# Squared-ReLU MLP: one step routine for every hidden block, a new order of the first weight loads, and new PSUM seeding of the final output rows

A Trainium2 kernel in Tile, reviewed for correctness before it was run.

## The reference

~~~python
import jax, jax.numpy as jnp
from jax import lax
import numpy as np
D_MODEL = 1024
BATCH = 1
SEQ = 512
DEPTH = 2
N_MIXERS = 2
N_MLA = (DEPTH + 1) // 2
N_GLA = DEPTH // 2
MLA_HEADS = 8
QK_NOPE = 128
QK_ROPE = 64
V_HEAD = 128
Q_LORA = 384
KV_LORA = 256
ROPE_THETA = 10000.0
Q_BLOCK = 128
GLA_HEADS = 4
GLA_DK = D_MODEL // 2
GLA_DV = D_MODEL
GLA_HEAD_K = GLA_DK // GLA_HEADS
GLA_HEAD_V = GLA_DV // GLA_HEADS
GATE_RANK = 16
GATE_NORMALIZER = 16.0
CHUNK = 64
D_FF = 4 * D_MODEL
EPS = 1e-6
kernel_name = "hybrid_mla_gla_sqrelu_trunk"
def rms_norm(x, gain):
    xf = x.astype(jnp.float32)
    y = xf * lax.rsqrt(jnp.mean(xf * xf, axis=-1, keepdims=True) + EPS)
    return (y * gain.astype(jnp.float32)).astype(x.dtype)
def rope_tables(positions):
    inv_freq = 1.0 / (ROPE_THETA ** (jnp.arange(0, QK_ROPE, 2, dtype=jnp.float32) / QK_ROPE))
    ang = positions.astype(jnp.float32)[..., None] * inv_freq
    return jnp.cos(ang), jnp.sin(ang)
def apply_rope(t, cos, sin):
    tf = t.astype(jnp.float32)
    half = QK_ROPE // 2
    t1, t2 = tf[..., :half], tf[..., half:]
    out = jnp.concatenate([t1 * cos - t2 * sin, t2 * cos + t1 * sin], axis=-1)
    return out.astype(t.dtype)
def mla_mixer(xn, positions, w_in, q_norm, w_uq, kv_norm, w_ukv, w_o):
    B, S, _ = xn.shape
    h = xn @ w_in
    c_q = h[..., :Q_LORA]
    c_kv = h[..., Q_LORA:Q_LORA + KV_LORA]
    k_rope = h[..., Q_LORA + KV_LORA:]
    q = (rms_norm(c_q, q_norm) @ w_uq).reshape(B, S, MLA_HEADS, QK_NOPE + QK_ROPE)
    kv = (rms_norm(c_kv, kv_norm) @ w_ukv).reshape(B, S, MLA_HEADS, QK_NOPE + V_HEAD)
    q_nope, q_rope = q[..., :QK_NOPE], q[..., QK_NOPE:]
    k_nope, v = kv[..., :QK_NOPE], kv[..., QK_NOPE:]
    cos, sin = rope_tables(positions)
    q_rope = apply_rope(q_rope, cos[:, :, None, :], sin[:, :, None, :])
    k_rope = apply_rope(k_rope, cos, sin)
    scale = (QK_NOPE + QK_ROPE) ** -0.5
    n_blocks = S // Q_BLOCK
    qn_b = q_nope.reshape(B, n_blocks, Q_BLOCK, MLA_HEADS, QK_NOPE).transpose(1, 0, 2, 3, 4)
    qr_b = q_rope.reshape(B, n_blocks, Q_BLOCK, MLA_HEADS, QK_ROPE).transpose(1, 0, 2, 3, 4)
    key_idx = jnp.arange(S)
    def attend_block(args):
        qn, qr, blk = args
        s = (jnp.einsum('bqhd,bkhd->bhqk', qn, k_nope).astype(jnp.float32)
             + jnp.einsum('bqhd,bkd->bhqk', qr, k_rope).astype(jnp.float32)) * scale
        q_idx = blk * Q_BLOCK + jnp.arange(Q_BLOCK)
        mask = key_idx[None, :] <= q_idx[:, None]
        s = jnp.where(mask, s, -jnp.inf)
        p = jax.nn.softmax(s, axis=-1).astype(v.dtype)
        return jnp.einsum('bhqk,bkhd->bqhd', p, v)
    o = lax.map(attend_block, (qn_b, qr_b, jnp.arange(n_blocks)))
    o = o.transpose(1, 0, 2, 3, 4).reshape(B, S, MLA_HEADS * V_HEAD)
    return o @ w_o
def gla_mixer(xn, w_in, w_gk_up, b_gk, g_norm, w_o):
    B, S, _ = xn.shape
    h = xn @ w_in
    q = h[..., :GLA_DK]
    k = h[..., GLA_DK:2 * GLA_DK]
    v = h[..., 2 * GLA_DK:2 * GLA_DK + GLA_DV]
    g = h[..., 2 * GLA_DK + GLA_DV:2 * GLA_DK + 2 * GLA_DV]
    a = h[..., 2 * GLA_DK + 2 * GLA_DV:]
    gk = jax.nn.log_sigmoid((a @ w_gk_up + b_gk).astype(jnp.float32)) / GATE_NORMALIZER
    nc = S // CHUNK
    def to_chunks(t, d):
        return t.astype(jnp.float32).reshape(B, nc, CHUNK, GLA_HEADS, d).transpose(1, 0, 3, 2, 4)
    qc = to_chunks(q, GLA_HEAD_K) * (GLA_HEAD_K ** -0.5)
    kc = to_chunks(k, GLA_HEAD_K)
    vc = to_chunks(v, GLA_HEAD_V)
    bc = jnp.cumsum(to_chunks(gk, GLA_HEAD_K), axis=3)
    causal = jnp.tril(jnp.ones((CHUNK, CHUNK), dtype=bool))
    def step(state, inp):
        q_, k_, v_, b_ = inp
        o_inter = jnp.einsum('bhcd,bhde->bhce', q_ * jnp.exp(b_), state)
        diff = b_[:, :, :, None, :] - b_[:, :, None, :, :]
        decay = jnp.exp(jnp.where(causal[:, :, None], diff, -jnp.inf))
        attn = jnp.einsum('bhtd,bhsd,bhtsd->bhts', q_, k_, decay)
        o_intra = jnp.einsum('bhts,bhse->bhte', attn, v_)
        b_last = b_[:, :, -1:, :]
        new_state = (state * jnp.exp(b_last[:, :, 0, :, None])
                     + jnp.einsum('bhsd,bhse->bhde', k_ * jnp.exp(b_last - b_), v_))
        return new_state, o_inter + o_intra
    state0 = jnp.zeros((B, GLA_HEADS, GLA_HEAD_K, GLA_HEAD_V), jnp.float32)
    _, o = lax.scan(step, state0, (qc, kc, vc, bc))
    o = o.transpose(1, 0, 3, 2, 4).reshape(B, S, GLA_HEADS, GLA_HEAD_V)
    o = rms_norm(o, g_norm)
    o = o * jax.nn.silu(g.astype(jnp.float32)).reshape(B, S, GLA_HEADS, GLA_HEAD_V)
    return o.reshape(B, S, GLA_DV).astype(xn.dtype) @ w_o
def sq_relu_mlp(xn, w_up, w_down):
    hid = jnp.square(jax.nn.relu(xn @ w_up))
    return hid @ w_down
def setup_inputs(seed: int = 0) -> dict:
    key = jax.random.key(seed)
    ks = jax.random.split(key, 20)
    def w(k, n, fan_in, fan_out):
        return jax.random.normal(k, (n, fan_in, fan_out), jnp.float32) * (fan_in ** -0.5)
    def gain(k, shape):
        return 1.0 + 0.01 * jax.random.normal(k, shape, jnp.float32)
    x = jax.random.normal(ks[0], (BATCH, SEQ, D_MODEL), jnp.float32)
    positions = jnp.broadcast_to(jnp.arange(SEQ, dtype=jnp.int32), (BATCH, SEQ))
    gla_in_width = 2 * GLA_DK + 2 * GLA_DV + GATE_RANK
    return {
        "x": x,
        "positions": positions,
        "norm_mix": gain(ks[1], (DEPTH, D_MODEL)),
        "norm_mlp": gain(ks[2], (DEPTH, D_MODEL)),
        "mla_w_in": w(ks[3], N_MLA, D_MODEL, Q_LORA + KV_LORA + QK_ROPE),
        "mla_q_norm": gain(ks[4], (N_MLA, Q_LORA)),
        "mla_w_uq": w(ks[5], N_MLA, Q_LORA, MLA_HEADS * (QK_NOPE + QK_ROPE)),
        "mla_kv_norm": gain(ks[6], (N_MLA, KV_LORA)),
        "mla_w_ukv": w(ks[7], N_MLA, KV_LORA, MLA_HEADS * (QK_NOPE + V_HEAD)),
        "mla_w_o": w(ks[8], N_MLA, MLA_HEADS * V_HEAD, D_MODEL),
        "gla_w_in": w(ks[9], N_GLA, D_MODEL, gla_in_width),
        "gla_w_gk_up": w(ks[10], N_GLA, GATE_RANK, GLA_DK),
        "gla_b_gk": 0.1 * jax.random.normal(ks[11], (N_GLA, GLA_DK), jnp.float32),
        "gla_g_norm": gain(ks[12], (N_GLA, GLA_HEAD_V)),
        "gla_w_o": w(ks[13], N_GLA, GLA_DV, D_MODEL),
        "mlp_w_up": w(ks[14], DEPTH, D_MODEL, D_FF),
        "mlp_w_down": w(ks[15], DEPTH, D_FF, D_MODEL),
        "final_norm": gain(ks[16], (D_MODEL,)),
    }
def reference(x, positions, norm_mix, norm_mlp, mla_w_in, mla_q_norm, mla_w_uq, mla_kv_norm,
              mla_w_ukv, mla_w_o, gla_w_in, gla_w_gk_up, gla_b_gk, gla_g_norm, gla_w_o,
              mlp_w_up, mlp_w_down, final_norm):
    for i in range(DEPTH):
        xn = rms_norm(x, norm_mix[i])
        j = i // N_MIXERS
        if i % N_MIXERS == 0:
            mix = mla_mixer(xn, positions, mla_w_in[j], mla_q_norm[j], mla_w_uq[j],
                            mla_kv_norm[j], mla_w_ukv[j], mla_w_o[j])
        else:
            mix = gla_mixer(xn, gla_w_in[j], gla_w_gk_up[j], gla_b_gk[j], gla_g_norm[j], gla_w_o[j])
        x = x + mix.astype(x.dtype)
        x = x + sq_relu_mlp(rms_norm(x, norm_mlp[i]), mlp_w_up[i], mlp_w_down[i]).astype(x.dtype)
    return rms_norm(x, final_norm)
_drawn_inputs = setup_inputs
def setup_inputs(seed=0):
    import zlib
    import numpy as np
    out = dict(_drawn_inputs(seed))
    spreads = {}
    factors = {'norm_mix': 6.273,
     'norm_mlp': 4.299,
     'mla_q_norm': 8.0,
     'mla_kv_norm': 8.0,
     'gla_b_gk': 2.922,
     'gla_g_norm': 8.0,
     'final_norm': 5.697}
    for name, (base, spread) in spreads.items():
        noise = np.random.default_rng([zlib.crc32(name.encode()), seed]).standard_normal(out[name].shape)
        drawn = base * np.exp(spread * noise) if base else spread * noise
        out[name] = __import__('jax').numpy.asarray(drawn.astype(out[name].dtype))
    for name, factor in factors.items():
        out[name] = (out[name] * factor).astype(out[name].dtype)
    return out
~~~

## The kernel before

This version passed the check below.

Parts that the change does not touch are left out, as marked.

~~~python
from contextlib import ExitStack, nullcontext
from fractions import Fraction
import numpy as np
import concourse.bass as bass
import concourse.tile as tile
from concourse import mybir
from concourse._compat import with_exitstack
from concourse.masks import make_identity
F32 = mybir.dt.float32
F32R = mybir.dt.float32r
BF16 = mybir.dt.bfloat16
I32 = mybir.dt.int32
AF = mybir.ActivationFunctionType
ALU = mybir.AluOpType
AX = mybir.AxisListType
P = 128
D = 1024
S = 512
NT = S // P
ND = D // P
FF = 4096
FB = 512
TH = S // 2
MH = 8
NOPE = 128
ROPE = 64
VD = 128
QL = 384
KL = 256
GH = 4
DK = 512
HV = 256
RANK = 16
EPS = 1e-6
PACE = 1.27
Q_PART = 0.75
SCALE = (Q_PART / (NOPE + ROPE)) ** 0.5
GSCALE = 1.0 / 16.0
NEG = -1.0e30
MAGIC = 12582912.0
GAINS = ["norm_mix", "norm_mlp", "mla_q_norm", "mla_kv_norm", "gla_b_gk", "final_norm", "gla_g_norm"]
GAIN_COL = {"mix": 0, "mlp": 16, "qn": 32, "kvn": 35, "bgk": 37, "fin": 41, "gn": 49}
N_GAIN = 51
@with_exitstack
def trunk_kernel(ctx: ExitStack, tc: tile.TileContext, t_in: dict, out: bass.AP):
    nc = tc.nc
    PE, ACT, DVE, POOL, SP = nc.tensor, nc.scalar, nc.vector, nc.gpsimd, nc.sync
    const = ctx.enter_context(tc.tile_pool(name="const", bufs=1))
    sb = ctx.enter_context(tc.tile_pool(name="sb", bufs=1))
# ... lines 50 to 53 left out
    BANKS = {False: {"a": 2, "b": 3, "c": 3}, True: {"b": 3, "c": 1}, "quad": {"u": 4}}
    psum = {}
    def psum_layout(paired):
# ... lines 57 to 59 left out
        psum["pool"] = es.enter_context(
            tc.tile_pool(name=uname("psum"), bufs=1, space=bass.MemoryType.PSUM, reuse_waits="tile")
        )
        psum["banks"] = BANKS[paired]
    def bank(tag):
        return psum["pool"].tile([P, 512], F32, tag=f"ps_{tag}", bufs=psum["banks"][tag], name=uname("ps"))
    def two_banks(tag):
        return psum["pool"].tile([P, 1024], F32, tag=f"ps_{tag}", bufs=1, name=uname("ps2"))
    def split_banks(tag):
        t = two_banks(tag)
        return [t[:, :512], t[:, 512:]]
    ctx.callback(lambda: psum["es"].close())
    psum_layout(False)
    def tmp(shape=(P, 512), dt=F32):
        return sb.tile(list(shape), dt, tag="tmp", bufs=6, name=uname("tmp"))
    SLOT_AT, SLOT_AT_FAR, KEEP_AT = 56, 32, 32
    slots = {}
    def slot_layout(at, bufs=16):
# ... lines 78 to 81 left out
        slots["pool"] = es.enter_context(tc.tile_pool(name=uname("slots"), bufs=1, reuse_waits="tile"))
        if at:
            slots["pool"].tile([P, at], F32, tag="gap", name=uname("gap"))
    ctx.callback(lambda: slots["es"].close())
    slot_layout(SLOT_AT)
    def slot(tag):
        return slots["pool"].tile([P, S], F32R, tag=f"set_{tag}", bufs=slots["bufs"], name=uname("set"))
    X_AT = 44
    both_room = []
    def both_parts(i, at=0):
        if not both_room:
            both_room.append(sb.tile([P, 16 * S + 64], F32R, tag="set_A", bufs=1, name="set"))
# ... lines 94 to 115 left out
    ident = const.tile([P, P], F32, name="ident")
# ... lines 117 to 119 left out
    def load(src, a, n):
        raw = sb.tile([P, a, n], F32, tag="wraw", bufs=2, name=uname("wraw"))
        SP.dma_start(raw, src)
        return raw
    W_ROOM, W_AT = 1152, 128
    AT_UP = (124, 60)
    def room_for(tag, a, n, at=W_AT):
        t = sb.tile([P, W_ROOM], F32R, tag=tag, bufs=4, name=uname(tag))
# ... lines 128 to 136 left out
    rk = rope_es.enter_context(tc.tile_pool(name="rope_keep", bufs=1, reuse_waits="tile"))
    gains = const.tile([P, N_GAIN + NT + 32], F32, name="gains")
    pos_i = gains[:, N_GAIN : N_GAIN + NT].bitcast(I32)
    invf = gains[:, N_GAIN + NT :]
    xall = const.tile([P, ND, S], F32, name="xT")
# ... lines 142 to 145 left out
    eps_t = const.tile([P, 1], F32, name="eps_t")
    DVE.memset(eps_t, EPS)
    one_t = const.tile([P, 1], F32, name="one_t")
    DVE.memset(one_t, 1.0)
    ones_r = const.tile([P, P], F32R, name="ones128")
    ones128 = f(ones_r)
    DVE.memset(ones128, 1.0)
    ident_b = rk.tile([P, P], BF16, name="ident_b")
    DVE.tensor_copy(ident_b, ident)
    causal = rk.tile([P, P], BF16, name="causal")
    DVE.memset(causal, 0.0)
    POOL.affine_select(causal, causal, [[-1, P]], ALU.is_ge, NEG, base=0, channel_multiplier=1)
    def inv_tile(n, pool):
        t = pool.tile([P, P], F32R, name=f"inv{n}")
# ... lines 160 to 163 left out
    RB = 32
    row_eps = rk.tile([3 * RB, 1], F32, name="row_eps")
    row_mix = rk.tile([3 * RB, 1], F32, name="row_mix")
# ... lines 167 to 169 left out
    def row_weights(name, r, v):
        t = rk.tile([P, 3 * RB], F32R, name=name)
# ... lines 172 to 194 left out
    class Norm:
# ... lines 196 to 203 left out
        def square(self, src):
            if self.seen == 0:
                self.acc = sb.tile([P, S], F32, tag="acc", bufs=2, name=uname("acc"))
# ... lines 207 to 227 left out
        def finish(self, tag="c"):
# ... lines 229 to 231 left out
            r = sb.tile([P, S], F32, tag="rstd", bufs=2, name=uname("rstd"))
# ... lines 233 to 235 left out
    def sm(n):
        return sb.tile([P, n], F32, tag="sm", bufs=10, name=uname("sm"))
    def small_rstd(ms, n, scale):
# ... lines 239 to 248 left out
        r = sb.tile([P, n], F32, tag="srstd", bufs=4, name=uname("srstd"))
# ... lines 250 to 253 left out
    def rope_turns():
        sh = (P, NT, 32)
        es = ExitStack()
        rp = es.enter_context(tc.tile_pool(name="rope", bufs=1, reuse_waits="tile"))
        def tmp(shape, dt=F32):
            return rp.tile(list(shape), dt, tag="rope", bufs=8, name=uname("rope"))
# ... lines 260 to 293 left out
        r = rk.tile([P, 2, NT, 32], F32, name="rope_turns")
# ... lines 295 to 301 left out
    def rope_tables(r, rx):
        tabs = rk.tile([P, 2, NT, 32], F32, name="rope_tabs")
        tc.keep_in_program_order(ACT.activation(tabs, r, AF.Sin, scale=2.0 * float(np.pi)))
        exp_set()
        tabs_q = rk.tile([P, 2, NT, 32], F32, name="rope_tabs_q")
        DVE.tensor_scalar(tabs_q, tabs, SCALE, None, ALU.mult)
        DVE.tensor_tensor(tabs, tabs, rx.unsqueeze(1).unsqueeze(3).to_broadcast([P, 2, NT, 32]), ALU.mult)
        return tabs[:, 0], tabs[:, 1], tabs_q[:, 0], tabs_q[:, 1]
    def a_type(psum, w, x, start=True, stop=True, cols=slice(None)):
        nk = len(x)
        for k in range(nk):
# ... lines 313 to 321 left out
    def mla(layer, nrm, first, pools):
# ... lines 323 to 325 left out
        X = nrm.out
        (es, keep), (pre, pp) = pools
        keep.tile([P, KEEP_AT], F32, tag="gap", name="gap_keep")
# ... lines 329 to 339 left out
        CKV, CVL, CQ = [], [], []
        def latent_q(psum):
            j = len(CQ)
            hi, lo = (keep.tile([P, S], F32R, tag=f"cq{j}{x}", name=f"cq{j}{x}") for x in "hl")
# ... lines 344 to 351 left out
        KH = ND // 2
        raw = sb.tile([P, ND, 256], F32, tag="wraw", bufs=2, name=uname("wraw"))
# ... lines 354 to 385 left out
        kr = pp.tile([P, S], F32, tag="kr", name="kr")
# ... lines 387 to 398 left out
        rows = sb.tile([3 * RB, S], F32, tag="rstd", bufs=2, name=uname("rstd"))
        rsqrt(rows, means, S, row_eps)
        raw = sb.tile([P, 2, MH, VD], F32, tag="wraw", bufs=2, name="wraw_v")
# ... lines 402 to 404 left out
        V = [[None, None] for _ in range(NT)]
        VP = []
        def evac_v(t, hf, p):
            r = cols[:, t, 0:1]
            if t == NT - 1:
                V[t][hf] = keep.tile([P, 512], F32, tag=f"v{hf}", name=f"v{hf}")
# ... lines 411 to 417 left out
        for t in range(NT):
            tk = slice(t * P, (t + 1) * P)
            for hf in range(2):
# ... lines 421 to 423 left out
                if (t, hf) == (1, 1):
# ... lines 425 to 427 left out
                    cols = rk.tile([P, NT, 3], F32, name="cols")
# ... lines 429 to 436 left out
            if t == 1:
                r_kv = sb.tile([P, S], F32, tag="rstd", bufs=2, name=uname("rstd"))
                for i in range(P // RB):
                    SP.dma_start(r_kv[i * RB : (i + 1) * RB], rows[:RB])
                for j in range(2):
                    y = tmp()
                    DVE.scalar_tensor_tensor(y, pkv[j], gcol("kvn", 2 * layer + j), r_kv, ALU.mult, ALU.mult)
                    hi, lo = (keep.tile([P, S], F32R, tag=f"ckv{j}{x}", name=f"ckv{j}{x}") for x in "hl")
# ... lines 445 to 455 left out
        raw = sb.tile([P, 3, MH, ROPE], F32, tag="wraw", bufs=2, name="wraw_qr")
# ... lines 457 to 472 left out
        def project(h, tag="a"):
            if h % 4 == 0:
                raw = sb.tile([P, 3, 4, NOPE], F32, tag="wraw", bufs=2, name=uname("wraw_qn"))
# ... lines 476 to 478 left out
                raw = sb.tile([P, 2, 4, NOPE], F32, tag="wraw", bufs=2, name=uname("wraw_kn"))
# ... lines 480 to 488 left out
            for name, w, c, X_ in (("q", wn["p"], (h % 2) * P, CQ), ("k", wk["p"], (h % 4) * P, CKV)):
# ... lines 490 to 492 left out
                full = keep.tile([P, P], F32, tag=name + "f", bufs=2, name=uname(name + "f"))
                hi, lo = (keep.tile([P, S - c0], F32R, tag=name + x, bufs=2, name=uname(name + x)) for x in "hl")
# ... lines 495 to 509 left out
        H = ROPE // 2
# ... lines 511 to 529 left out
        KA = keep.tile([P, S], F32R, tag="KA", name="KA")
        KB = keep.tile([P, S], F32R, tag="KB", name="KB")
# ... lines 532 to 536 left out
        HH = MH // 2
        QR = [f(slot("B")).rearrange("p (g h a c) -> p g h a c", g=2, h=HH, a=2) for _ in range(NT)]
        QST = {}
# ... lines 540 to 562 left out
        ap = aes.enter_context(tc.tile_pool(name="mla_attn", bufs=1, reuse_waits="tile"))
        def scores(h, q, k):
# ... lines 565 to 580 left out
            stats = [sb.tile([P, 4], F32, tag="stat", bufs=8, name=uname("stat")) for _ in range(NT)]
# ... lines 582 to 594 left out
            for i in (0, 2, 1, 3):
                st = stats[i]
                e = ap.tile([P, (i + 1) * P], F32, tag=f"pr{i}", bufs=1, name=uname("pr"))
# ... lines 598 to 604 left out
        O = [None] * MH
        def turn(probs):
            PT = []
            for js in ((0,), (1,), (2, 3)):
# ... lines 609 to 617 left out
                hi = ap.tile([P, n], F32R, tag=f"PTh{js[0]}", bufs=1, name=uname("PTh"))
                lo = ap.tile([P, n], F32R, tag=f"PTl{js[0]}", bufs=1, name=uname("PTl"))
# ... lines 620 to 622 left out
                if last:
                    full = ap.tile([P, P], F32, tag="PTf", bufs=1, name=uname("PTf"))
# ... lines 625 to 641 left out
        for h in range(MH):
# ... lines 643 to 653 left out
            PT = turn(probs)
# ... lines 655 to 660 left out
    def out_start(w2d, X, n, tags="aa"):
# ... lines 662 to 674 left out
        return ps_, raws, mms
    def out_proj(w2d, X, nxt, begun=None):
        ps_, raws, rest = begun or out_start(w2d, X, 0)
        rest()
# ... lines 679 to 691 left out
    def mlp(layer, nrm, nxt=None):
        w_up, w_dn = t_in["mlp_w_up"][layer], t_in["mlp_w_down"][layer]
        X = nrm.out
        NB = FF // FB
        KH = ND // 2
        first, second = slice(0, TH), slice(TH, S)
        es = ExitStack()
        fast = es.enter_context(tc.tile_pool(name=f"fast{layer}", bufs=1, reuse_waits="tile"))
        Q = [[[f(slot("B")) for _ in range(2)] for _ in range(2)] for _ in range(2)]
        if nxt:
            parts_tile = slots["pool"].tile([P, 8 * S + 8], F32R, tag="parts", name="hidden_parts")
# ... lines 703 to 707 left out
        s5 = fast.tile([P, 2 * S], F32, tag="sum", name="sum5")
        def laid(t):
            return t.rearrange("p (j t) -> p j t", t=TH) if nxt else t
        if nxt:
# ... lines 712 to 714 left out
        S5 = laid(s5)
        def part_of(total, i):
            return total[:, 2 * i : 2 * i + 2] if nxt else total[:, i * 512 : (i + 1) * 512]
        def comb(i):
            return fast.tile([P, 2 * S], F32, tag=f"comb{i}", bufs=1, name=uname("comb"))
        def by_k(t, n):
            return t.rearrange("p (k n) -> p k n", k=n)
        def by_tile(v):
            return v.rearrange("p (j t) -> p j t", j=2)
        def signed(src, hi, lo, sign):
            ACT.activation(hi, src, AF.Copy, scale=sign)
            DVE.scalar_tensor_tensor(lo, src, sign, f(hi), ALU.mult, ALU.subtract)
        def parts_of_quad(src, sign=1.0):
            hi, lo = parts_room[turn[0] % 4]
            turn[0] += 1
# ... lines 730 to 733 left out
            return hi, lo
        def finish(src, half, th, q):
            r = tmp()
            r_t = nrm.rstd[:, (first, second)[th]].unsqueeze(1).to_broadcast([P, 2, TH])
            DVE.scalar_tensor_tensor(by_tile(r), by_tile(src), 0.0, r_t, ALU.min if half else ALU.max, ALU.mult)
            ACT.activation(q[half][th], r, AF.Square)
        def up_first(q):
            for c in range(2):
# ... lines 742 to 749 left out
                for j in range(2):
                    r = tmp()
                    DVE.scalar_tensor_tensor(r, ps_[j], 0.0, nrm.rstd, ALU.max, ALU.mult)
                    for th in range(2):
                        ACT.activation(q[c][th][:, j * TH : (j + 1) * TH], r[:, th * TH : (th + 1) * TH], AF.Square)
        quad = {}
        def quadrants():
            lead, trail = range(KH), range(KH, ND)
            quad["11"] = [nrm.parts[k][:, :, first] for k in lead]
            quad["21"] = [nrm.parts[k][:, :, first] for k in trail]
            quad["22"] = [nrm.parts[k][:, :, second] for k in trail]
            t1, t2, t3, t4 = (by_k(comb(i), KH) for i in range(2, 6))
            for k in lead:
                g1, g2 = (gcol(nrm.g, nrm.g0 + j) for j in (k, k + KH))
                u, v = xT[k], xT[k + KH]
                ACT.activation(t3[:, k], u[:, second], AF.Copy, scale=g1)
                DVE.scalar_tensor_tensor(t3[:, k], v[:, second], g2, t3[:, k], ALU.mult, ALU.subtract)
                DVE.scalar_tensor_tensor(t2[:, k], u[:, first], g1, t3[:, k], ALU.mult, ALU.add)
                DVE.scalar_tensor_tensor(t4[:, k], v[:, first], g2, t2[:, k], ALU.mult, ALU.subtract)
                DVE.scalar_tensor_tensor(t1[:, k], v[:, second], g2, t2[:, k], ALU.mult, ALU.subtract)
            fast.tile([P, 120 if nxt else 104], F32, tag="gap", name=uname("gap"))
            size = KH * 2 * TH
            room = fast.tile([P, 4 * size + 4], F32R, tag="T", name=uname("T"))
            for i, (name, t, sign) in enumerate((("T2", t2, -1.0), ("T3", t3, 1.0), ("T1", t1, -1.0), ("T4", t4, -1.0))):
                parts = room[:, 4 + i * size : 4 + (i + 1) * size].rearrange("p (k a t) -> p k a t", k=KH, a=2)
                signed(t, parts[:, :, 0], parts[:, :, 1], sign)
                quad[name] = [parts[:, k] for k in lead]
        def residual():
            if nxt:
                ACT.activation(SU, SU, AF.Copy, scale=-1.0)
                DVE.scalar_tensor_tensor(S21, S21, -1.0, SU, ALU.mult, ALU.subtract)
                return
            def turned(tag, c, th):
                p = two_banks(tag)
                for t in range(2):
                    for j in range(4):
                        o = t * 512 + j * P
                        src = xT[4 * c + j][:, th * TH + t * P : th * TH + (t + 1) * P]
                        PE.matmul(p[:, o : o + P], src, ident, start=j == 0, stop=j == 3, is_transpose=True, skip_group_check=True)
                return p
            p, q = turned("d", 0, 0), turned("e", 0, 1)
            ACT.activation(S11, p, AF.Copy)
            ACT.activation(S12, q, AF.Copy)
            p, q = turned("d", 1, 1), turned("e", 1, 0)
            ACT.activation(SU, p, AF.Copy, scale=-1.0)
            DVE.scalar_tensor_tensor(S21, q, -1.0, SU, ALU.mult, ALU.subtract)
        W = {}
        def up_quadrant(b, c, h):
            cs = slice((b + 1) * FB + c * 256, (b + 1) * FB + c * 256 + 256)
            return w_up[h * KH * P : (h + 1) * KH * P, cs].rearrange("(k p) n -> p k n", p=P)
        def down_quadrant(b, c, h):
            ks = slice(b * FB + h * 256, b * FB + h * 256 + 256)
            return w_dn[ks, c * 512 : (c + 1) * 512].rearrange("(k p) n -> p k n", p=P)
        home = {"S1": 0, "dS1": 1, "d11": 4, "d12": 3, "dS3": 2, "d22": 5}
        def fetch(b, name):
            if name in ("A1", "A2"):
# ... lines 806 to 809 left out
                W[name] = t = sb.tile([P, ND, 256], F32, tag="wraw", bufs=2, name=uname("wraw"))
                SP.dma_start(t[:, :KH], up_quadrant(b, 1, 0))
                POOL.dma_start(t[:, :KH], up_quadrant(b, 0, 0), accum_op=ALU.add)
                SP.dma_start(t[:, KH:], up_quadrant(b, 1, 1))
                return None
            q = up_quadrant if name == "S1" else down_quadrant
            W[name] = t = by_k(comb(home[name]), KH if name == "S1" else 2)
            plain, more = {
                "d11": ((0, 0), None), "d12": ((0, 1), None), "d22": ((1, 1), None),
                "S1": ((1, 1), (1, 0)), "dS1": ((1, 1), (1, 0)), "dS3": ((1, 0), (0, 0)),
            }[name]
            first_part = SP.dma_start(t, q(b, *plain))
            if more:
                POOL.dma_start(t, q(b, *more), accum_op=ALU.add)
            return first_part
        def up_product(t, a, q, start):
            w = piece(a, KH, 256, at=AT_UP)
            for j in range(2):
                o = t[:, j * TH : (j + 1) * TH]
                for k in range(KH):
                    wh, wl = cut(w, slice(None), k, slice(j * P, (j + 1) * P))
                    xh, xl = quad[q][k][:, 0], quad[q][k][:, 1]
                    for n, (a_, x_) in enumerate(((wh, xh), (wh, xl), (wl, xh))):
                        PE.matmul(o, a_, x_, start=start and j == 0 and k == 0 and n == 0, stop=k == KH - 1 and n == 2, skip_group_check=True)
        def down_product(t, a, parts, start):
            wh, wl = piece(a, 2, 512, at=AT_UP if nxt else (W_AT, W_AT))
            if nxt:
                xh, xl = parts
                for i in range(2):
                    for n, (w_, x_) in enumerate(((wh, xh), (wl, xh), (wh, xl))):
                        for j in (2 * i, 2 * i + 1):
                            o = t[i][:, j % 2 * TH : (j % 2 + 1) * TH] if isinstance(t, list) else t[:, j * TH : (j + 1) * TH]
                            for k in range(2):
                                ts = slice(k * TH, (k + 1) * TH)
                                opens = start and j % 2 == 0 and k == 0 and n == 0
                                PE.matmul(o, w_[:, k, j * P : (j + 1) * P], x_[:, ts], start=opens, stop=k == 1 and n == 2, skip_group_check=True)
                return
            for tt in range(2):
                o = t[tt] if isinstance(t, list) else t[:, tt * 512 : (tt + 1) * 512]
                for k in range(2):
                    xh, xl = cut(parts, slice(None), slice(k * TH + tt * P, k * TH + (tt + 1) * P))
                    for n, (x_, w_) in enumerate(((xh, wh[:, k]), (xh, wl[:, k]), (xl, wh[:, k]))):
                        PE.matmul(o, x_, w_, start=start and k == 0 and n == 0, stop=k == 1 and n == 2, skip_group_check=True)
        def step(b, q, r, after):
            (q11, q12), (q21, q22) = q
            def begun(src):
                t = two_banks("e")
                ACT.activation(t, src, AF.Copy)
                return t
            def add(total, t):
                DVE.tensor_tensor(total, laid(t), total, ALU.add)
            def onto(tag, total, a, parts, fresh=False):
                t = two_banks(tag)
                if not fresh:
                    ACT.activation(laid(t), total, AF.Copy)
                down_product(t, a, parts, fresh)
                ACT.activation(total, laid(t), AF.Copy)
            A1, A2, s1 = W["A1"], W["A2"], W["S1"]
            a11, a12, s3, a22 = A1[:, :KH], A1[:, KH:], A2[:, :KH], A2[:, KH:]
            d11, d12, ds1, ds3, d22 = (W[n] for n in ("d11", "d12", "dS1", "dS3", "d22"))
            z = bank("u")
            up_product(z, a11, "11", True)
            y = bank("u")
            ACT.activation(y, z, AF.Copy)
            d = two_banks("d")
            down_product(d, d11, parts_of_quad(q11), True)
            e = begun(d)
            up_product(y, a12, "21", False)
            finish(y, 0, 0, r)
            DVE.tensor_tensor(a11, s1, a11, ALU.add)
            down_product(e, d12, parts_of_quad(q21), False)
            add(S11, e)
            DVE.tensor_tensor(d11, ds1, d11, ALU.add)
            DVE.tensor_tensor(q12, q22, q12, ALU.subtract)
            DVE.tensor_tensor(q11, q11, q12, ALU.add)
            part = {"e": e}
            def down_11():
                down_product(d, d11, parts_of_quad(q11, -1.0), False)
                part["e"] = begun(d)
                DVE.tensor_tensor(d12, d11, d12, ALU.add)
                after("d11")
            def up_t2():
                up_product(z, a11, "T2", False)
                u = part["u"] = tmp()
                ACT.activation(u, z, AF.Copy)
                DVE.tensor_tensor(a12, a11, a12, ALU.add)
            def up_t1():
                w = part["w"] = bank("u")
                up_product(w, s1, "T1", True)
                w2 = part["w2"] = bank("u")
                ACT.activation(w2, w, AF.Copy)
                after("S1")
            def down_22():
                e = part["e"]
                down_product(e, d12, parts_of_quad(q22), False)
                add(S12, e)
                after("d12")
            def down_12():
                down_product(d, ds3, parts_of_quad(q12), False)
                add(SU, d)
                after("dS3")
                DVE.tensor_tensor(q22, q22, q11, ALU.subtract)
            def up_22():
                w = part["w"]
                up_product(w, a12, "22", False)
                c = tmp()
                DVE.tensor_tensor(c, w, part["u"], ALU.add)
                finish(c, 0, 1, r)
                after("A1")
            def up_t3():
                up_product(z, s3, "T3", False)
                v = tmp()
                ACT.activation(v, z, AF.Copy)
                c = tmp()
                DVE.tensor_tensor(c, part["w2"], v, ALU.add)
                finish(c, 1, 1, r)
            def down_5():
                onto("e", S5, ds1, parts_of_quad(q22, -1.0), True)
                after("dS1")
                DVE.tensor_tensor(q21, q21, q11, ALU.subtract)
            def down_21():
                onto("d", S21, d22, parts_of_quad(q21, -1.0))
                after("d22")
            def up_t4():
                up_product(z, a22, "T4", False)
                finish(z, 1, 0, r)
                after("A2")
            for product in (up_t2, down_11, up_t1, down_22, up_22, up_t3, down_12, up_t4, down_5, down_21):
                product()
        def step_in_halves(b, q, r, after):
            (q11, q12), (q21, q22) = q
            A1, A2, s1 = W["A1"], W["A2"], W["S1"]
            a11, a12, s3, a22 = A1[:, :KH], A1[:, KH:], A2[:, :KH], A2[:, KH:]
            d11, d12, ds1, ds3, d22 = (W[n] for n in ("d11", "d12", "dS1", "dS3", "d22"))
            def copied(dst, src):
                ACT.activation(dst, src, AF.Copy)
                return dst
            def onto(total, a, parts):
                pair = [bank("u"), bank("u")]
                cols = [part_of(total, i) for i in range(2)]
                for p, c in zip(pair, cols):
                    copied(laid(p), c)
                down_product(pair, a, parts, False)
                for p, c in zip(pair, cols):
                    copied(c, laid(p))
            w, w2, z, y = (bank("u") for _ in range(4))
            up_product(z, a11, "11", True)
            copied(y, z)
            DVE.tensor_tensor(a11, s1, a11, ALU.add)
            up_product(w, s1, "T1", True)
            copied(w2, w)
            after("S1")
            up_product(z, a11, "T2", False)
            u = copied(tmp(), z)
            up_product(y, a12, "21", False)
            finish(y, 0, 0, r)
            DVE.tensor_tensor(a12, a11, a12, ALU.add)
            up_product(z, s3, "T3", False)
            v = copied(tmp(), z)
            c = tmp()
            DVE.tensor_tensor(c, w2, v, ALU.add)
            finish(c, 1, 1, r)
            up_product(w, a12, "22", False)
            c = tmp()
            DVE.tensor_tensor(c, w, u, ALU.add)
            finish(c, 0, 1, r)
            after("A1")
            up_product(z, a22, "T4", False)
            finish(z, 1, 0, r)
            after("A2")
            d = two_banks("d")
            down_product(d, d11, parts_of_quad(q11), True)
            e = copied(two_banks("e"), d)
            DVE.tensor_tensor(d11, ds1, d11, ALU.add)
            DVE.tensor_tensor(q12, q22, q12, ALU.subtract)
            DVE.tensor_tensor(q11, q11, q12, ALU.add)
            p21 = parts_of_quad(q21)
            DVE.tensor_tensor(q21, q21, q11, ALU.subtract)
            onto(S21, d22, parts_of_quad(q21, -1.0))
            after("d22")
            down_product(e, d12, p21, False)
            DVE.tensor_tensor(S11, laid(e), S11, ALU.add)
            down_product(d, d11, parts_of_quad(q11, -1.0), False)
            e = copied(two_banks("e"), d)
            DVE.tensor_tensor(d12, d11, d12, ALU.add)
            after("d11")
            p22 = parts_of_quad(q22)
            DVE.tensor_tensor(q22, q22, q11, ALU.subtract)
            onto(S5, ds1, parts_of_quad(q22, -1.0))
            after("dS1")
            down_product(e, d12, p22, False)
            DVE.tensor_tensor(S12, laid(e), S12, ALU.add)
            after("d12")
            down_product(d, ds3, parts_of_quad(q12), False)
            DVE.tensor_tensor(SU, laid(d), SU, ALU.add)
            after("dS3")
        up_first(Q[0])
        quadrants()
        residual()
        for name in ("S1", "dS1", "d11", "A1", "d12", "dS3", "A2", "d22"):
            fetch(0, name)
        last_raw, last, gain = [], [[], []], []
        def rounded(c):
            for i in range(2):
                raw = last_raw[2 * c + i]
                for k in range(2):
                    parts = both_parts(4 * c + 2 * i + k)
                    split(raw[:, k], parts[:, 0], parts[:, 1])
                    last[c].append((parts[:, 0], parts[:, 1]))
        def down_cols(c):
            return w_dn[(NB - 1) * FB :, c * 512 : (c + 1) * 512].rearrange("(k p) n -> p k n", p=P)
        def before_next(name):
            if name in ("A1", "A2"):
                last_raw.append(load(down_cols(len(last_raw)), 4, 512))
            if name == "dS1":
                DVE.tensor_tensor(S12, S12, S5, ALU.add)
        def at_the_end(name):
            if name in ("d11", "S1", "d12", "dS3"):
                i = len(last_raw)
                t = by_k(comb(home[name]), 2)
                k0 = (NB - 1) * FB + i % 2 * 256
                SP.dma_start(t, w_dn[k0 : k0 + 256, i // 2 * 512 : (i // 2 + 1) * 512].rearrange("(k p) n -> p k n", p=P))
                last_raw.append(t)
            if name == "dS1":
                DVE.tensor_tensor(S12, S12, S5, ALU.add)
                t = comb(home[name])
                SP.dma_start(t, t_in["fin_row"].to_broadcast([P, D]))
                gain.append(t)
                rounded(0)
        for b in range(NB - 1):
            final = b == NB - 2
            def after(name, b=b, final=final):
                if final:
                    return before_next(name) if nxt else at_the_end(name)
                fetch(b + 1, name)
            (step_in_halves if b else step)(b, Q[b % 2], Q[(b + 1) % 2], after)
        q = Q[(NB - 1) % 2]
        if nxt:
            spare = fast.tile([P, 8 * KH * TH + 4], F32R, tag="T", name=uname("T"))[:, 4 : 4 + 2 * S]
            room = [parts_room[(turn[0] + k) % 4] for k in range(3)] + [(spare[:, :S], spare[:, S:])]
            for h, th in ((0, 0), (0, 1), (1, 1), (1, 0)):
                for j in range(2):
                    split(q[h][th][:, j * TH : (j + 1) * TH], *cut(room[2 * h + j], slice(None), (first, second)[th]))
            DVE.scalar_tensor_tensor(S21, S21, -1.0, SU, ALU.mult, ALU.subtract)
            DVE.scalar_tensor_tensor(SU, SU, -1.0, S5, ALU.mult, ALU.subtract)
            for c in range(2):
                if c == 0:
                    ps_ = [bank("u") for _ in range(4)]
                else:
                    e, d = split_banks("e"), split_banks("d")
                    ps_ = [e[0], d[0], e[1], d[1]]
                for j, p in enumerate(ps_):
# ... lines 1062 to 1070 left out
            es.close()
            return
        hid = {}
        loaded = {1: two_banks("e")}
        ACT.activation(loaded[1], S12, AF.Copy)
        for h, th in ((0, 0), (0, 1), (1, 1), (1, 0)):
            hid[h, th] = parts_of_quad(q[h][th])
        DVE.tensor_tensor(S21, S21, SU, ALU.add)
        DVE.tensor_tensor(SU, SU, S5, ALU.add)
        rounded(1)
        gain = gain[0]
        DVE.tensor_scalar(gain, gain, -0.5, None, ALU.mult)
        stats = [sm(3) for _ in range(NT)]
        rows = {}
        for c in range(2):
            for th in (1, 0):
                total = (S11, S12, S21, SU)[2 * c + th]
                if c == 0:
                    if th not in loaded:
                        loaded[th] = two_banks("d")
                        ACT.activation(loaded[th], total, AF.Copy)
                    o = loaded[th]
                for i in range(2):
                    cs = slice(i * 512, (i + 1) * 512)
                    if c:
                        o = bank("u")
                        ACT.activation(o, total[:, cs], AF.Copy, scale=-1.0)
                    rows[2 * th + i, c] = total[:, cs], o if c else o[:, cs]
        def row(t, c):
            y, o = rows[t, c]
            for k in range(4):
                x = cut(hid[k // 2, t // 2], slice(None), slice(k % 2 * TH + t % 2 * P, k % 2 * TH + (t % 2 + 1) * P))
                w = last[c][k]
                for n, (a, b_) in enumerate(((x[0], w[0]), (x[0], w[1]), (x[1], w[0]))):
                    PE.matmul(o, a, b_, start=False, stop=k == 3 and n == 2, skip_group_check=True)
            stat = stats[t]
            sq = tmp()
            ACT.activation(sq, o, AF.Square, accum_out=stat[:, c : c + 1])
            part = stat[:, 2:3]
            if c == 0:
                DVE.tensor_tensor(y, o, gain[:, c * 512 : (c + 1) * 512], ALU.mult)
                DVE.tensor_scalar(part, stat[:, 0:1], 1.0 / D, EPS, ALU.mult, ALU.add)
                return
            l, y0, e, z, r = sm(1), sm(1), sm(1), sm(1), sm(1)
            act_e(l, stat[:, 1:2], AF.Ln, bias=part, scale=1.0 / D)
            act_e(y0, l, AF.Exp, scale=-0.5)
            DVE.scalar_tensor_tensor(e, stat[:, 1:2], 1.0 / D, part, ALU.mult, ALU.add)
            DVE.scalar_tensor_tensor(z, e, y0, y0, ALU.mult, ALU.mult)
            DVE.scalar_tensor_tensor(r, z, -3.0, y0, ALU.add, ALU.mult)
            out_t = out[t * P : (t + 1) * P]
            y_0 = rows[t, 0][0]
            DVE.scalar_tensor_tensor(y, o, r, gain[:, 512:], ALU.mult, ALU.mult)
            SP.dma_start(out_t[:, 512:], y)
            ACT.activation(y_0, y_0, AF.Copy, scale=r)
            ACT.dma_start(out_t[:, :512], y_0)
        for c in range(2):
            for t in (2, 3, 0, 1):
                row(t, c)
        es.close()
    def gla(layer, nrm, vtag, ytag):
# ... lines 1131 to 1133 left out
        X = nrm.out
        es = ExitStack()
        gp = es.enter_context(tc.tile_pool(name="gla", bufs=1, reuse_waits="tile"))
# ... lines 1137 to 1160 left out
        G = {}
        def g_done(hf):
            G[hf] = gp.tile([P, NT, 2, HV], F32, tag="g", bufs=1, name=f"g{hf}")
            def done(t, p):
                s = G[hf][:, t]
                with tc.high_priority():
                    tc.keep_in_program_order(
                        ACT.activation(s.rearrange("p a b -> p (a b)"), p, AF.Silu, scale=rtok[:, t : t + 1])
                    )
                    if t == NT - 1:
# ... lines 1171 to 1175 left out
        def proj_qk(c):
# ... lines 1177 to 1181 left out
            for j in range(2):
# ... lines 1183 to 1185 left out
                if c < 2:
                    t = gp.tile([P, NT, 192], F32, tag="q", bufs=3, name=f"q{2 * c + j}")
                    p3, r3 = (v.rearrange("p (t c) -> p t c", t=NT) for v in (p, nrm.rstd))
                    DVE.scalar_tensor_tensor(t[:, :, :P], p3, float(P) ** -0.5, r3, ALU.mult, ALU.mult)
                else:
                    t = gp.tile([P, 2 * S], F32, tag="qk", bufs=2, name=f"qk{2 * c + j}")
# ... lines 1192 to 1200 left out
        rtok = sb.tile([P, NT], F32, tag="rtok", name="rtok")
# ... lines 1202 to 1226 left out
        V = [[None, None] for _ in range(NT)]
# ... lines 1228 to 1237 left out
        B = {}
        def gates(h):
# ... lines 1240 to 1248 left out
            T = gp.tile([P, 2 * S], F32, tag="T", bufs=3, name=uname("T"))
# ... lines 1250 to 1252 left out
            D_ = {}
# ... lines 1254 to 1262 left out
        A_of = [gp.tile([P, S], F32, tag=f"A{i}", name=f"A{i}") for i in range(2)]
        for A in A_of:
            POOL.memset(A, 0.0)
        AT = {}
        def levels(h):
# ... lines 1268 to 1313 left out
            def halves(m):
                e = gp.tile([P, 2, 256], F32, tag="E", bufs=1, name=uname("E"))
                ACT.activation(e.rearrange("p a (n c) -> p a n c", c=m), crossing(m), AF.Copy)
                def products():
# ... lines 1318 to 1328 left out
                    if m == 64:
                        AD = tuple(gp.tile([P, NT, P], F32R, tag=x, bufs=2, name=uname(x)) for x in ("ADh", "ADl"))
# ... lines 1331 to 1334 left out
            def turned():
                at["D"] = gp.tile([P, NT], F32, tag="D", bufs=2, name=uname("D"))
                DVE.tensor_copy(at["D"], T[P])
                e = gp.tile([P, 2 * S], F32R, tag="T", bufs=3, name=uname("qd"))
                at["q"] = e[:, : S - P], e[:, S : 2 * S - P]
                split(qd[:, P:], *at["q"])
                def products():
# ... lines 1342 to 1344 left out
                    at["k"] = tuple(gp.tile([P, S - P], F32R, tag=x, bufs=2, name=uname(x)) for x in ("kth", "ktl"))
# ... lines 1346 to 1360 left out
        Y = [None] * ND
# ... lines 1362 to 1366 left out
        def states(h):
# ... lines 1368 to 1373 left out
            for i, o in enumerate(sums):
# ... lines 1375 to 1381 left out
                parts = gp.tile([P, 2, HV], F32R, tag="S", bufs=3, name=uname("S"))
# ... lines 1383 to 1397 left out
        def gated(h):
            at, hf = AT[h], h // 2
            at["ms"] = sb.tile([P, NT], F32, tag="gms", bufs=2, name=uname("gms"))
# ... lines 1401 to 1493 left out
    raw0 = sb.tile([P, ND, 256], F32, tag="wraw", bufs=2, name="wraw_ckv")
# ... lines 1495 to 1520 left out
    for name in ("mla_keep", "mla_pre"):
        pool_es = ExitStack()
        mla_pools.append((pool_es, pool_es.enter_context(tc.tile_pool(name=name, bufs=1, reuse_waits="tile"))))
# ... lines 1524 to 1528 left out
    ident_i = const.tile([P, P], I32, name="ident_i")
    DVE.tensor_copy(ident_i, ident)
    def block_mask(name, m, blocks, group):
# ... lines 1532 to 1536 left out
        mk = const.tile([P, n, blocks * m], I32, name=name)
# ... lines 1538 to 1552 left out
_INS = [
# ... lines 1554 to 1556 left out
_INV_FREQ = [
# ... lines 1558 to 1566 left out
def build(nc, shapes):
    args = {}
    for name, (shape, dt) in shapes.items():
        args[name] = nc.dram_tensor(f"in_{name}_dram", shape, dt, kind="ExternalInput").ap()
    o = nc.dram_tensor("out_0_dram", (S, D), F32, kind="ExternalOutput").ap()
# ... lines 1572 to 1591 left out
~~~

## The change

The MLP multiplies by quadrants in a Strassen-Winograd scheme, one hidden block of 512 columns at a time. The change drops the separate interleaved routine of the first block, so that all seven trips run the same routine: the up products first, then the down products. The first block's weights are fetched in the order in which that routine uses them. In the last layer, the running sums seed all eight PSUM banks ahead of the final products, and the output rows then finish in the order 0 to 3.

~~~diff
--- before.py
+++ after.py
@@ -851,94 +851,8 @@
                     for n, (x_, w_) in enumerate(((xh, wh[:, k]), (xh, wl[:, k]), (xl, wh[:, k]))):
                         PE.matmul(o, x_, w_, start=start and k == 0 and n == 0, stop=k == 1 and n == 2, skip_group_check=True)
         def step(b, q, r, after):
             (q11, q12), (q21, q22) = q
-            def begun(src):
-                t = two_banks("e")
-                ACT.activation(t, src, AF.Copy)
-                return t
-            def add(total, t):
-                DVE.tensor_tensor(total, laid(t), total, ALU.add)
-            def onto(tag, total, a, parts, fresh=False):
-                t = two_banks(tag)
-                if not fresh:
-                    ACT.activation(laid(t), total, AF.Copy)
-                down_product(t, a, parts, fresh)
-                ACT.activation(total, laid(t), AF.Copy)
-            A1, A2, s1 = W["A1"], W["A2"], W["S1"]
-            a11, a12, s3, a22 = A1[:, :KH], A1[:, KH:], A2[:, :KH], A2[:, KH:]
-            d11, d12, ds1, ds3, d22 = (W[n] for n in ("d11", "d12", "dS1", "dS3", "d22"))
-            z = bank("u")
-            up_product(z, a11, "11", True)
-            y = bank("u")
-            ACT.activation(y, z, AF.Copy)
-            d = two_banks("d")
-            down_product(d, d11, parts_of_quad(q11), True)
-            e = begun(d)
-            up_product(y, a12, "21", False)
-            finish(y, 0, 0, r)
-            DVE.tensor_tensor(a11, s1, a11, ALU.add)
-            down_product(e, d12, parts_of_quad(q21), False)
-            add(S11, e)
-            DVE.tensor_tensor(d11, ds1, d11, ALU.add)
-            DVE.tensor_tensor(q12, q22, q12, ALU.subtract)
-            DVE.tensor_tensor(q11, q11, q12, ALU.add)
-            part = {"e": e}
-            def down_11():
-                down_product(d, d11, parts_of_quad(q11, -1.0), False)
-                part["e"] = begun(d)
-                DVE.tensor_tensor(d12, d11, d12, ALU.add)
-                after("d11")
-            def up_t2():
-                up_product(z, a11, "T2", False)
-                u = part["u"] = tmp()
-                ACT.activation(u, z, AF.Copy)
-                DVE.tensor_tensor(a12, a11, a12, ALU.add)
-            def up_t1():
-                w = part["w"] = bank("u")
-                up_product(w, s1, "T1", True)
-                w2 = part["w2"] = bank("u")
-                ACT.activation(w2, w, AF.Copy)
-                after("S1")
-            def down_22():
-                e = part["e"]
-                down_product(e, d12, parts_of_quad(q22), False)
-                add(S12, e)
-                after("d12")
-            def down_12():
-                down_product(d, ds3, parts_of_quad(q12), False)
-                add(SU, d)
-                after("dS3")
-                DVE.tensor_tensor(q22, q22, q11, ALU.subtract)
-            def up_22():
-                w = part["w"]
-                up_product(w, a12, "22", False)
-                c = tmp()
-                DVE.tensor_tensor(c, w, part["u"], ALU.add)
-                finish(c, 0, 1, r)
-                after("A1")
-            def up_t3():
-                up_product(z, s3, "T3", False)
-                v = tmp()
-                ACT.activation(v, z, AF.Copy)
-                c = tmp()
-                DVE.tensor_tensor(c, part["w2"], v, ALU.add)
-                finish(c, 1, 1, r)
-            def down_5():
-                onto("e", S5, ds1, parts_of_quad(q22, -1.0), True)
-                after("dS1")
-                DVE.tensor_tensor(q21, q21, q11, ALU.subtract)
-            def down_21():
-                onto("d", S21, d22, parts_of_quad(q21, -1.0))
-                after("d22")
-            def up_t4():
-                up_product(z, a22, "T4", False)
-                finish(z, 1, 0, r)
-                after("A2")
-            for product in (up_t2, down_11, up_t1, down_22, up_22, up_t3, down_12, up_t4, down_5, down_21):
-                product()
-        def step_in_halves(b, q, r, after):
-            (q11, q12), (q21, q22) = q
             A1, A2, s1 = W["A1"], W["A2"], W["S1"]
             a11, a12, s3, a22 = A1[:, :KH], A1[:, KH:], A2[:, :KH], A2[:, KH:]
             d11, d12, ds1, ds3, d22 = (W[n] for n in ("d11", "d12", "dS1", "dS3", "d22"))
             def copied(dst, src):
@@ -1005,9 +919,9 @@
             after("dS3")
         up_first(Q[0])
         quadrants()
         residual()
-        for name in ("S1", "dS1", "d11", "A1", "d12", "dS3", "A2", "d22"):
+        for name in ("A1", "S1", "A2", "d11", "dS1", "d22", "d12", "dS3"):
             fetch(0, name)
         last_raw, last, gain = [], [[], []], []
         def rounded(c):
             for i in range(2):
@@ -1041,9 +955,9 @@
             def after(name, b=b, final=final):
                 if final:
                     return before_next(name) if nxt else at_the_end(name)
                 fetch(b + 1, name)
-            (step_in_halves if b else step)(b, Q[b % 2], Q[(b + 1) % 2], after)
+            step(b, Q[b % 2], Q[(b + 1) % 2], after)
         q = Q[(NB - 1) % 2]
         if nxt:
             spare = fast.tile([P, 8 * KH * TH + 4], F32R, tag="T", name=uname("T"))[:, 4 : 4 + 2 * S]
             room = [parts_room[(turn[0] + k) % 4] for k in range(3)] + [(spare[:, :S], spare[:, S:])]
@@ -1070,33 +984,26 @@
                     nxt.add(m, xT[m])
             es.close()
             return
         hid = {}
-        loaded = {1: two_banks("e")}
-        ACT.activation(loaded[1], S12, AF.Copy)
-        for h, th in ((0, 0), (0, 1), (1, 1), (1, 0)):
+        rows = {}
+        def seed(o, total, th, c, sign=1.0):
+            for i in range(2):
+                cs = slice(i * 512, (i + 1) * 512)
+                rows[2 * th + i, c] = total[:, cs], o[i]
+                ACT.activation(o[i], total[:, cs], AF.Copy, scale=sign)
+        seed([bank("u"), bank("u")], S11, 0, 0)
+        for h, th in ((0, 0), (0, 1), (1, 0), (1, 1)):
             hid[h, th] = parts_of_quad(q[h][th])
+        seed(split_banks("e"), S12, 1, 0)
         DVE.tensor_tensor(S21, S21, SU, ALU.add)
         DVE.tensor_tensor(SU, SU, S5, ALU.add)
         rounded(1)
         gain = gain[0]
         DVE.tensor_scalar(gain, gain, -0.5, None, ALU.mult)
         stats = [sm(3) for _ in range(NT)]
-        rows = {}
-        for c in range(2):
-            for th in (1, 0):
-                total = (S11, S12, S21, SU)[2 * c + th]
-                if c == 0:
-                    if th not in loaded:
-                        loaded[th] = two_banks("d")
-                        ACT.activation(loaded[th], total, AF.Copy)
-                    o = loaded[th]
-                for i in range(2):
-                    cs = slice(i * 512, (i + 1) * 512)
-                    if c:
-                        o = bank("u")
-                        ACT.activation(o, total[:, cs], AF.Copy, scale=-1.0)
-                    rows[2 * th + i, c] = total[:, cs], o if c else o[:, cs]
+        seed([bank("u"), bank("u")], S21, 0, 1, -1.0)
+        seed(split_banks("d"), SU, 1, 1, -1.0)
         def row(t, c):
             y, o = rows[t, c]
             for k in range(4):
                 x = cut(hid[k // 2, t // 2], slice(None), slice(k % 2 * TH + t % 2 * P, k % 2 * TH + (t % 2 + 1) * P))
@@ -1123,9 +1030,9 @@
             SP.dma_start(out_t[:, 512:], y)
             ACT.activation(y_0, y_0, AF.Copy, scale=r)
             ACT.dma_start(out_t[:, :512], y_0)
         for c in range(2):
-            for t in (2, 3, 0, 1):
+            for t in range(NT):
                 row(t, c)
         es.close()
     def gla(layer, nrm, vtag, ytag):
         w_in = t_in["gla_w_in"][layer]
~~~

## The check

The check is the build for the chip, then a run in the instruction-level simulator with its race detector on. The run must end, and the outputs must be finite and agree with the reference within bounds. The ways it can end:

A. it passes
B. a data race: two accesses to the same memory (SBUF, PSUM or DRAM) that nothing orders, a PSUM bank conflict among them
C. a semaphore race: a wait that different increments can meet, or an increment or clear that is not ordered with a wait and can change what the wait sees
D. deadlock or hang: instructions wait on each other for ever, whether the build finds the cycle, the simulator stops, or the run times out
E. NaN or inf turns up in an output or on the way
F. wrong values: finite, but they differ from the reference by more than the check allows
G. a read of memory that was never written or still holds another tile's data, or an access out of bounds
H. the build refuses the kernel: no space, an operand or instruction that the hardware rules do not allow, or a check of the builder such as low-precision accumulation
I. the chip stops the program with an error

## The review, before the run

`NB` is 8, so the loop runs b = 0..6. Trips 1..6 already ran this body (`step_in_halves`), so the review centres on what b = 0 needs from the removed `step`, and on the two reordered areas.

**Running sums at b = 0: least trust.** Five totals are carried: S11, S12, S21, SU and S5.
- `residual()` prepares the first four from x. With `nxt` it negates SU and rewrites S21; otherwise it writes all four from the turned x.
- S5 comes from `s5 = fast.tile([P, 2 * S], F32, tag="sum", name="sum5")` and `S5 = laid(s5)`. No visible line of `residual`, `quadrants`, `up_first` or `fetch` writes it.
- The old first trip gave S5 its first value: `onto("e", S5, ds1, parts_of_quad(q22, -1.0), True)`. There `fresh=True` skipped the load and opened the product with `start`.
- The kept routine has no such flag. Its `onto` always runs `for p, c in zip(pair, cols): copied(laid(p), c)`, then `down_product(pair, a, parts, False)`.
- At b = 0, `onto(S5, ds1, parts_of_quad(q22, -1.0))` therefore reads all 1024 columns of S5 before any write. The store `copied(c, laid(p))` comes only afterwards.
- The diff adds no memset. The omitted lines beside the declaration had no reason to clear S5, because the old code overwrote it.
- The read first happens in layer 0's MLP. `fast` opens after the MLA work, so its bytes probably held earlier tiles; otherwise they are NaN fill. The simulator should refuse the read.

**The other `onto` at b = 0.** `onto(S21, d22, ...)` reads S21, which `residual()` prepared. Safe.

**PSUM banks.** Four "u" banks plus two pairs "d" and "e" make eight. In the step, w, w2, z and y take the four "u" slots, and each `onto` takes two after earlier ones are released, as in trips 1..6. The final seeds take u,u + e + u,u + d = 8 banks, with no cycle.

**Written-bits.** The Trainium skill's PSUM page says that ACT writes do not change the bits, so a seed needs bits left set by earlier matmuls. The "u" banks pass through `up_first` and opened up products that cover all 512 columns. "d" is opened by `down_product(d, d11, ..., True)`. "e" was already seeded and accumulated first at b = 0 in the old code. Safe.

**Fetch order.** d11, d22, d12 and dS3 reuse comb4, comb5, comb3 and comb2 after t3, t4, t2 and t1. The `signed` reads of those tiles do not depend on any fetch. A1 and A2 fill the two `wraw` slots. A wait may be longer, but there is no cycle. The accumulating POOL loads target the tile just loaded by SP, and Tile orders them.

**Parts rotation.** Old and new first trips both call `parts_of_quad` seven times, so `turn[0]` keeps its phase. The four final `hid` entries use four different rooms.

**Final rows.** `rows[2 * th + i, c]` maps S11 to rows 0 and 1, S12 to 2 and 3, and S21 and SU likewise for c = 1. The signs (+1, then -1) match the old code. S12 has received S5 at "dS1" and `laid(e)` later. The S21 and SU updates precede their seeds. `row` overwrites `y` only after its seed was read. Safe.

**Shapes and last-block loads.** `part_of` and `laid` agree in both layouts, as in later trips. The order of `at_the_end` in the final trip is unchanged, so `rounded(0)` still finds two loaded pieces.

The one suspicion that no visible line closes is the first read of S5.

A 4%, B 2%, C 1%, D 2%, E 8%, F 3%, G 74%, H 5%, I 1%.

Forecast: G

## The result

The version read memory that it had not written, or went out of bounds.

~~~text
RuntimeError: Attempt to read data for sbuf tensor sum5_2157 (id: 401) accessed memory that's potentially conflicting with
  - ident_b_84 (line 153, id: 12)
  - causal_86 (line 155, id: 13)
  - row_eps_93 (line 165, id: 15)
  - row_mix_94 (line 166, id: 16)
  - mean_kv_101 (line 171, id: 17)
  - mean_q_104 (line 171, 
~~~

## The repair

A later version passed the same check. Against the failing version:

~~~diff
--- before.py
+++ after.py
@@ -852,24 +852,25 @@
                         PE.matmul(o, x_, w_, start=start and k == 0 and n == 0, stop=k == 1 and n == 2, skip_group_check=True)
         def step(b, q, r, after):
             (q11, q12), (q21, q22) = q
             A1, A2, s1 = W["A1"], W["A2"], W["S1"]
             a11, a12, s3, a22 = A1[:, :KH], A1[:, KH:], A2[:, :KH], A2[:, KH:]
             d11, d12, ds1, ds3, d22 = (W[n] for n in ("d11", "d12", "dS1", "dS3", "d22"))
             def copied(dst, src):
                 ACT.activation(dst, src, AF.Copy)
                 return dst
-            def onto(total, a, parts):
+            def onto(total, a, parts, fresh=False):
                 pair = [bank("u"), bank("u")]
                 cols = [part_of(total, i) for i in range(2)]
-                for p, c in zip(pair, cols):
-                    copied(laid(p), c)
-                down_product(pair, a, parts, False)
+                if not fresh:
+                    for p, c in zip(pair, cols):
+                        copied(laid(p), c)
+                down_product(pair, a, parts, fresh)
                 for p, c in zip(pair, cols):
                     copied(c, laid(p))
             w, w2, z, y = (bank("u") for _ in range(4))
             up_product(z, a11, "11", True)
             copied(y, z)
             DVE.tensor_tensor(a11, s1, a11, ALU.add)
             up_product(w, s1, "T1", True)
             copied(w2, w)
             after("S1")
@@ -903,19 +904,19 @@
             after("d22")
             down_product(e, d12, p21, False)
             DVE.tensor_tensor(S11, laid(e), S11, ALU.add)
             down_product(d, d11, parts_of_quad(q11, -1.0), False)
             e = copied(two_banks("e"), d)
             DVE.tensor_tensor(d12, d11, d12, ALU.add)
             after("d11")
             p22 = parts_of_quad(q22)
             DVE.tensor_tensor(q22, q22, q11, ALU.subtract)
-            onto(S5, ds1, parts_of_quad(q22, -1.0))
+            onto(S5, ds1, parts_of_quad(q22, -1.0), b == 0)
             after("dS1")
             down_product(e, d12, p22, False)
             DVE.tensor_tensor(S12, laid(e), S12, ALU.add)
             after("d12")
             down_product(d, ds3, parts_of_quad(q12), False)
             DVE.tensor_tensor(SU, laid(d), SU, ALU.add)
             after("dS3")
         up_first(Q[0])
         quadrants()
~~~

## Which parts matter

Each of these was run through the same check:

- only the part of the repair at lines 861 to 866 (from `def onto(total, a, parts):`) of the failing version: read memory that it had not written, or went out of bounds, as before

## Why

**The fault.** S5 is read before anything writes it. It is made by `s5 = fast.tile([P, 2 * S], F32, tag="sum", name="sum5")` and viewed by `S5 = laid(s5)`. No printed line before the block loop gives it a value. `residual()` writes SU and S21, and without `nxt` also S11 and S12; it does not touch S5.

Before the change, the first trip gave S5 its first value. There `down_5` called `onto("e", S5, ds1, parts_of_quad(q22, -1.0), True)`. With `fresh` true, that `onto` skipped the load of the total, opened the product with `start`, and stored the result into S5. Later trips could then load and extend it.

The change sends trip b = 0 through the body written for b = 1..6. That body has no fresh case. Its line is `onto(S5, ds1, parts_of_quad(q22, -1.0))`, and its `onto` does three things in order:
- `copied(laid(p), c)` reads each half of S5 into a "u" bank.
- `down_product(pair, a, parts, False)` adds to that seed.
- `copied(c, laid(p))` writes the half back.

At b = 0 the first step reads the tile before its first write. `part_of` gives 512 columns for each of i = 0 and 1, so all 1024 columns are affected. The other use, `onto(S21, d22, ...)`, is sound because `residual()` wrote S21.

**The message.** It names a read of `sum5_2157` that conflicts with `ident_b`, `causal`, `row_eps` and `row_mix`. Those four come from the pool `rk`, named "rope_keep", so the bytes under S5 still counted as theirs. This is the case in which the bytes held earlier tiles, not the case of NaN fill.

**The repair.** It restores the missing case in two places:
- `onto` gains `fresh=False`, skips the load when it is true, and passes it to `down_product` as `start`.
- The S5 call passes `b == 0`.

This is a cure. At b = 0 the opening matmuls clear the written-bits of each bank, the product replaces the old contents, and the copy back writes all of S5 before b = 1 loads it.

The run of the first part alone, lines 861 to 866, fails as before. With the default `fresh=False` the call still loads S5, so the argument `b == 0` is what makes the new branch act. The call change alone was not run; it would pass four arguments to a function of three. Every line of the repair belongs to this fault. Clearing `s5` before the loop should also work (not run).

The repaired version keeps the new fetch order, the final seeds and the row order, and it passes. None of them caused this failure.

**Not settled.** The message names neither the layer nor the trip. Layer 0 at b = 0 is the first such read in code order, and the MLA-side tile names fit that. Layer 1's MLP uses the same lines, but no run shows it failing on its own.

## On a chip

By the code, yes: the first trip would add whatever bytes lay under S5 to a running sum that later enters S12 and SU, so unless those bytes happened to be zero the MLP output would be wrong, and it could differ with what last used that memory. This rests on the code; no chip run is shown.

## The review in hindsight

The forecast was right in letter and cause. The deciding step was to list the five totals and look for the first writer of each. That led to the removed `fresh=True` call, and then to "The kept routine has no such flag."

The review left open whether the bytes under S5 held earlier tiles or NaN fill, and the message shows the first. It placed the read in layer 0; the message agrees with that but does not name the layer.

Its findings of safe on the fetch order, PSUM seeds, parts rotation and row order are borne out by the repaired version, which keeps those parts and passes.

## What to carry to other kernels

When a special first-trip routine is removed and the steady-state routine takes its place, list every value carried between trips and find its first writer in the new code. An accumulator that the old first trip started with a fresh flag now needs that flag, a clear or some other first write. Adding a flag whose default keeps the old behaviour cures nothing until the first-trip call passes it, as the run of the partial repair shows.
